# A change to a kernel

A Trainium2 kernel in raw Bass. Each change is traced through the code before it is run; then its result is given, and at the end why.

## The inputs

From the reference program:

~~~python
D_MODEL = 1024
BATCH = 1
SEQ = 512
DEPTH = 1
CHUNK = 64
Q_BLOCK = 128
FOX_HEADS = D_MODEL // 128
FOX_HD = 64
FOX_W = FOX_HEADS * FOX_HD
ML_HEADS = 4
ML_HD = D_MODEL // 8
ML_W = ML_HEADS * ML_HD
CONV_K = 4
N_MEM = 256
X_HEADS = 4
X_HD = D_MODEL // X_HEADS
D_FF = 4 * D_MODEL
N_BRANCH = 2
EPS = 1e-6
SPLIT_SIZES = (FOX_W, FOX_W, FOX_W, FOX_HEADS,
               2 * ML_W, ML_W, ML_W, ML_HEADS, ML_HEADS,
               N_BRANCH * D_MODEL)
IN_WIDTH = sum(SPLIT_SIZES)
SPLIT_POINTS = tuple(int(s) for s in np.cumsum(SPLIT_SIZES)[:-1])
kernel_name = "hybrid_fox_mlstm_gated_trunk"
_drawn_inputs = setup_inputs
def setup_inputs(seed: int = 0) -> dict:
    key = jax.random.key(seed)
    ks = jax.random.split(key, 32)
    f32 = jnp.float32
    def nrm(k, shape, fan_in):
        return jax.random.normal(k, shape, f32) * (fan_in ** -0.5)
    def gain(k, shape):
        return 1.0 + 0.02 * jax.random.normal(k, shape, f32)
    return {
        "x": jax.random.normal(ks[0], (BATCH, SEQ, D_MODEL), f32),
        "mem": jax.random.normal(ks[1], (BATCH, N_MEM, D_MODEL), f32),
        "norm_mix": gain(ks[2], (DEPTH, D_MODEL)),
        "norm_xattn": gain(ks[3], (DEPTH, D_MODEL)),
        "norm_mem": gain(ks[4], (DEPTH, D_MODEL)),
        "norm_mlp": gain(ks[5], (DEPTH, D_MODEL)),
        "w_in": nrm(ks[6], (DEPTH, D_MODEL, IN_WIDTH), D_MODEL),
        "b_fox_f": jax.random.uniform(ks[7], (DEPTH, FOX_HEADS), f32, 2.0, 5.0),
        "b_mlstm_i": 0.1 * jax.random.normal(ks[8], (DEPTH, ML_HEADS), f32),
        "b_mlstm_f": jax.random.uniform(ks[9], (DEPTH, ML_HEADS), f32, 3.0, 6.0),
        "b_gate": 0.01 * jax.random.normal(ks[10], (DEPTH, N_BRANCH * D_MODEL), f32),
        "conv_w": nrm(ks[11], (DEPTH, CONV_K, 2 * ML_W), CONV_K),
        "conv_b": 0.01 * jax.random.normal(ks[12], (DEPTH, 2 * ML_W), f32),
        "mlstm_norm": gain(ks[13], (DEPTH, ML_W)),
        "w_up_fox": nrm(ks[14], (DEPTH, FOX_W, D_MODEL), FOX_W),
        "w_up_mlstm": nrm(ks[15], (DEPTH, ML_W, D_MODEL), ML_W),
        "w_mix_out": nrm(ks[16], (DEPTH, D_MODEL, D_MODEL), D_MODEL),
        "w_xq": nrm(ks[17], (DEPTH, D_MODEL, D_MODEL), D_MODEL),
        "w_xkv": nrm(ks[18], (DEPTH, D_MODEL, 2 * D_MODEL), D_MODEL),
        "w_xo": nrm(ks[19], (DEPTH, D_MODEL, D_MODEL), D_MODEL),
        "w_mlp_in": nrm(ks[20], (DEPTH, D_MODEL, D_FF), D_MODEL),
        "w_mlp_out": nrm(ks[21], (DEPTH, D_FF, D_MODEL), D_FF),
        "norm_final": gain(ks[22], (D_MODEL,)),
    }
def setup_inputs(seed=0):
    import zlib
    import numpy as np
    out = dict(_drawn_inputs(seed))
    spreads = {}
    factors = {'norm_mix': 4.647,
     'norm_xattn': 8.0,
     'norm_mem': 8.0,
     'norm_mlp': 9.179,
     'b_mlstm_i': 64.0,
     'b_gate': 8.0,
     'conv_b': 24.327,
     'mlstm_norm': 8.0,
     'norm_final': 22.46}
    for name, (base, spread) in spreads.items():
        noise = np.random.default_rng([zlib.crc32(name.encode()), seed]).standard_normal(out[name].shape)
        drawn = base * np.exp(spread * noise) if base else spread * noise
        out[name] = __import__('jax').numpy.asarray(drawn.astype(out[name].dtype))
    for name, factor in factors.items():
        out[name] = (out[name] * factor).astype(out[name].dtype)
    return out
~~~

## The kernel

This version passes the check below. Parts that the changes do not touch are left out, as marked.

~~~python
from contextlib import ExitStack
import concourse.bass as bass
from concourse import mybir
F32 = mybir.dt.float32
F32R = mybir.dt.float32r
BF16 = mybir.dt.bfloat16
I32 = mybir.dt.int32
ALU = mybir.AluOpType
ACT = mybir.ActivationFunctionType
AX_X = mybir.AxisListType.X
P = 128
TOK = 512
NT = TOK // P
DM = 1024
KT = DM // P
FF = 4 * DM
MEM = 256
FOX_HEADS, FOX_HD = 8, 64
ML_HEADS, ML_HD = 4, 128
X_HEADS, X_HD = 4, 256
HALF_W = 512
# ... lines 22 to 33 left out
PRODUCTS = 7
SUM_OF = ((0, 0), (1, 1), (0, 1), (0, 1), (1, 1), (0, 0), (1, 0))
CHAIN = (0, 1, 0, 1, 0, 2, 0)
READ_BEFORE = {2: 0, 3: 1, 4: 2, 6: 4}
ADDED_BEFORE = {3: 2, 4: 1, 5: 0, 0: 5, 1: 4, 2: 3, 6: 6}
LAST_TILES = (0, 2, 1, 3)
# ... lines 40 to 47 stand in the diff
KB = 1024
ALIGN = 512
def make_units():
    u = [
        ("fox_v", "w_in", 0, KT, C_FV, NT),
        ("fox_q", "w_in", 0, KT, C_FQ, 4),
# ... lines 54 to 56 left out
        ("ml_v", "w_in", 0, KT, C_MV, NT),
# ... lines 58 to 84 left out
UNITS = make_units()
UNIT = {u[0]: n for n, u in enumerate(UNITS)}
# ... lines 87 to 110 left out
HALVES = make_halves()
# ... lines 112 to 128 left out
    for n, (name, w, row0, nk, col0, _) in enumerate(UNITS):
# ... lines 130 to 156 left out
LOTS, LOT_OF, FREED, SUM_NO = make_lots()
# ... lines 158 to 166 left out
def make_steps():
    steps = []
    at = {}
    def before(h, *what):
        at.setdefault(h, ([], []))[0].extend(what)
    def after(h, *what):
        at.setdefault(h, ([], []))[1].extend(what)
# ... lines 174 to 177 left out
    after(1, ("norm_turn", 1), ("norm_split", 1), ("norm", 2))
    after(2, ("norm_turn", 2), ("norm_split", 2), ("norm", 3))
    after(4, ("norm_turn", 3), ("norm_split", 3), ("split_weights", 4), ("split_weights", 5))
    before(first("fox_q") + 2, ("parameters", 0))
    before(first("fox_q") + 4, ("gates", 0))
    after(first("fox_q") + 4, ("gate_rows", 0))
# ... lines 184 to 218 stand in the diff
        w += 4 if h < ML_HEADS - 1 else 5
        before(w, ("ml_turn", h))
        if h < ML_HEADS - 1:
            after(w, ("ml_split", h))
        else:
            before(w, ("ml_split", h))
    for m in range(4):
        after(first("up_fox1") + m, ("merge_split", m))
    for m in range(4, KT):
        after(first("up_ml1") + m - 4, ("merge_split", m))
    h = first("mix0")
    for i in range(MEM // P):
        after(h + 2 * i + 2, ("norm", NT + i))
        after(h + 2 * i + 4, ("norm_turn", NT + i), ("norm_split", NT + i))
    for unit, n0, last in (("mix1", NT + 2, 5), ("x_out1", 2 * NT + 2, 6)):
        n = UNIT[unit]
        for i in range(NT):
            g = group_end(n, i) - 1
            after(group_end(n - 1, i) - 1, ("norm_first", n0 + i))
            after(g, ("norm", n0 + i))
            after(g + (last if i == NT - 1 else 4 if i == NT - 2 and unit == "x_out1" else 2), ("norm_turn", n0 + i), ("norm_split", n0 + i))
    after(first("x_out0") + 2, ("root_table", 0))
    n = UNIT[f"mlp_out{LAST}"]
    t0 = 3 * NT + 2
    for i, (m, q) in enumerate(((1, 3), (1, 4), (1, 4), (0, 5))):
        after(HALF_AT[(n, m, q)], ("norm_first", t0 + i))
    for i, (m, q) in enumerate(((0, 5), (0, 6))):
        after(HALF_AT[(n, m, q)], ("norm", t0 + i))
    after(len(HALVES) - 4, *[(step, t0 + i) for i in range(2) for step in ("norm_root", "norm_scale")])
    after(len(HALVES) - 3, ("norm", t0 + 2))
    after(len(HALVES) - 2, ("norm_root", t0 + 2))
    after(len(HALVES) - 1, ("norm_second", t0 + 3), ("norm", t0 + 3), ("norm_scale", t0 + 2), ("norm_root", t0 + 3),
          ("norm_scale", t0 + 3))
    for v in range(4 * (LAST + 1)):
        n, j = UNIT[f"mlp_in{v // 2}"], 2 * (v % 2) + 1
        after(group_end(n, j) - 1 + (1 if v % 4 < 3 else 0), ("act_sums", v))
    hx = first("x_q1")
    for h in range(X_HEADS):
        after(first("x_q0") + 2 * h, ("key_halves", h))
    for t in range(N_X):
        w = hx + (0, 2, 4, 6, 8, 10, 11, 13)[t]
        before(w + 2, ("turn", X0 + t))
# ... lines 261 to 326 left out
def trunk(nc, x, mem, norm_mix, norm_xattn, norm_mem, norm_mlp, w_in, b_fox_f, b_mlstm_i, b_mlstm_f,
# ... lines 328 to 332 left out
    with ExitStack() as ctx:
        def sem(name):
            return ctx.enter_context(nc.semaphore(name))
        def sb(name, shape, dt=F32):
            return ctx.enter_context(nc.sbuf_tensor(name, shape, dt))
        ident = sb("ident", [P, P])
        ident_b = sb("ident_b", [P, P], BF16)
        hide_b = sb("hide_b", [P, P], BF16)
        rows = FOX_HEADS + ML_HEADS
        pick = sb("pick", [P, rows], F32R)
        pick_row = sb("pick_row", [P, 16])
        n_param = CONV_K * KT + KT + 2 * KT + ML_HEADS
        param_rows = sb("param_rows", [n_param, P])
        param = sb("param", [P, n_param])
# ... lines 347 to 350 left out
        bias16 = sb("bias16", [P, 16])
        gate16 = sb("gate16", [P, NT, 16])
        w16_both = sb("w16_both", [P, KT, 48], F32R)
        soft16 = sb("soft16", [P, 3, NT, rows])
        late = sb("late", [P, 2])
        c_tile = sb("c_tile", [P, NT, rows])
        c_all = sb("c_all", [P, NT, rows])
        stat = sb("stat", [P, 2, 8])
        first_sum, first_mean = sb("first_sum", [P, NT]), sb("first_mean", [P, NT])
        second_sum = sb("second_sum", [P, 1])
        gain_rows = sb("gain_rows", [KT, P])
        gain_col = sb("gain_col", [P, KT])
        first_bias = sb("first_bias", [P, NT])
# ... lines 364 to 371 stand in the diff
        ml_stat = sb("ml_stat", [P, 10, NT])
        s0 = -(-nc.sbuf_base // ALIGN) * ALIGN
        a0 = s0 + 73 * KB
        def at(name, kb, shape, dt=F32):
            return nc.alloc_sbuf_tensor_at(name, shape, dt, offset=a0 + int(kb * KB))
        stage = [at(f"stage{i}", -73 + 8 * i, [P, LOT, HALF_W]) for i in range(STAGES)]
        stage.append(at(f"stage{STAGES}", 72, [P, LOT, HALF_W]))
        prob_b = at("prob_b", -57, [P, 2, TOK])
        decay = at("decay", -53, [P, P * NT * (NT + 1) // 2], F32R)
# ... lines 381 to 383 left out
        fq_hi, fk_hi = at("fq_hi", 0, [P, PAIRS, TOK], F32R), at("fk_hi", 8, [P, PAIRS, TOK], F32R)
        fq_lo, fk_lo = at("fq_lo", 70.5, [P, PAIRS, TOK], F32R), at("fk_lo", 78.5, [P, PAIRS, TOK], F32R)
        fox_v = at("fox_v", 16, [P, NT, HALF_W])
        ml_q, ml_k, ml_v = (at(n, 24 + 8 * i, [P, 4, TOK]) for i, n in enumerate(("ml_q", "ml_k", "ml_v")))
        yf_hi, yf_lo = at("yf_hi", 0, [P, 4, TOK], F32R), at("yf_lo", 8, [P, 4, TOK], F32R)
        ym_hi, ym_lo = at("ym_hi", 24, [P, 4, TOK], F32R), at("ym_lo", 32, [P, 4, TOK], F32R)
        prob = at("prob", 48, [P, 2, TOK])
        prob_t = at("prob_t", 52, [P, 2, TOK])
        dwt = at("dwt", 56, [P, TOK])
# ... lines 393 to 397 left out
        ml_h = at("ml_h", 66.25, [P, ML_HD * NT])
        ml_h2 = at("ml_h2", 68.25, [P, ML_HD * NT])
# ... lines 400 to 430 left out
        two = [ctx.enter_context(nc.psum_tensor(f"bank{2 * i}", [P, 2, 512], F32)) for i in range(4)]
        bank = [two[i // 2][:, i % 2, :] for i in range(8)]
# ... lines 433 to 458 left out
        s_fscore, s_fpeak, s_fexp, s_fprob = sem("s_fscore"), sem("s_fpeak"), sem("s_fexp"), sem("s_fprob")
        s_fturn, s_fpt, s_fvalue = sem("s_fturn"), sem("s_fpt"), sem("s_fvalue")
        s_score, s_peak, s_exp, s_prob = sem("s_score"), sem("s_peak"), sem("s_exp"), sem("s_prob")
        s_pturn, s_pt, s_value = sem("s_pturn"), sem("s_pt"), sem("s_value")
# ... lines 463 to 466 left out
        s_mdecay = sem("s_mdecay")
# ... lines 468 to 485 left out
            eng.wait_ge(s_taken[g % 2], g // 2 + 1)
        def group_done(eng, g):
            n = max(i for i in range(len(UNITS)) if GROUP0[i] <= g)
            eng.wait_ge(s_half, group_end(n, g - GROUP0[n]))
        def unit_done(eng, name):
# ... lines 491 to 498 stand in the diff
        def stage_pair(pair):
            lot, e, _ = LOT_OF[pair]
            return stage[LOTS[lot][3]][:, 2 * e:2 * e + 2, :]
        def lot_landed(eng, lot):
            eng.wait_ge(s_lot[LOTS[lot][3]], 16 * LOADS[lot])
# ... lines 504 to 509 left out
        def decay_at(i):
            return P * i * (i + 1) // 2
        def decay_tile(i, j):
            return decay[:, decay_at(i) + P * j:decay_at(i) + P * j + P]
# ... lines 514 to 527 left out
        def norm_columns(n):
            return (slice(HALF_W, DM), slice(0, HALF_W)) if n >= n_norm else (slice(0, HALF_W), slice(HALF_W, DM))
# ... lines 530 to 554 left out
        def _(sp):
# ... lines 556 to 559 left out
            for lot, (n, c, half, buf) in enumerate(LOTS):
                _, w, row0, nk, col0, _ = UNITS[n]
# ... lines 562 to 570 left out
                elif buf == 2:
                    sp.wait_ge(s_score, X0 + N_X)
# ... lines 573 to 582 left out
                if lot == 1:
                    load_x(2)
                    load_x(3)
                    row = 0
                    for v in (conv_w.rearrange("j (c p) -> (j c) p", p=P), conv_b.rearrange("(c p) -> c p", p=P),
                              b_gate.rearrange("(c p) -> c p", p=P), mlstm_norm.rearrange("(c p) -> c p", p=P)):
                        sp.dma_start(param_rows[row:row + v.shape[0], :], v).then_inc(s_param, 16)
# ... lines 590 to 598 left out
        def _(pool):
# ... lines 600 to 652 left out
            pool.wait_ge(s_value, X0)
            pool.wait_ge(s_hm, ML_HEADS)
            pool.dma_start(h_tok[:], x.rearrange("(i p) n -> p i n", p=P)).then_inc(s_residual, 16)
            pool.wait_ge(s_yml, ML_HEADS)
            pool.dma_start(mem_tok[:], mem.rearrange("(i p) n -> p i n", p=P)).then_inc(s_mem, 16)
            pool.wait_ge(s_merl, KT)
            def load_row(row, gains, s):
                pool.dma_start(row[:], gains.partition_broadcast(P)).then_inc(s, 16)
# ... lines 661 to 667 left out
            for i in range(NT):
                n, tile = n_norm + i, LAST_TILES[i]
                row, s_row, loads = norm_gains(n)
# ... lines 671 to 675 left out
                pool.tensor_tensor(first, first, row[:, c], ALU.mult).then_inc(s_weighed, 1)
        @block.scalar
        def _(act):
# ... lines 679 to 699 left out
            def take(g):
# ... lines 701 to 706 left out
                if k == "fox_q":
                    act.activation(fq_hi[:, j, :], b[:], ACT.Copy, scale=FOX_HD ** -0.5).then_inc(s_qhigh, 1)
                elif k == "fox_k":
                    copy(fk_hi[:, j, :], b[:]).then_inc(s_qhigh, 1)
                elif k == "fox_v":
                    copy(fox_v[:, j, :], b[:]).then_inc(free, 1)
                elif k == "ml_v":
                    copy(ml_v[:, j, :], b[:]).then_inc(free, 1)
                elif k in ("conv_q", "conv_k"):
# ... lines 716 to 724 left out
                    act.activation(conv_acc[:, c % 2, :], b[:], ACT.Identity, scale=conv_taps[:, c, 3:4],
                                   bias=conv_bias[:, c:c + 1]).then_inc(free, 1)
                elif k == "ml_o":
                    act.activation(ml_th[:, j, :], b[:], ACT.Tanh, scale=0.5).then_inc(free, 1)
                elif k in ("gate_fox", "gate_ml"):
# ... lines 730 to 735 left out
                    col = t + (KT if k == "gate_ml" else 0)
                    act.wait_ge(s_prep, 1)
                    act.activation(dst, b[:], ACT.Tanh, scale=0.5, bias=gate_bias[:, col:col + 1]).then_inc(free, 1)
# ... lines 739 to 774 left out
            def root_seed(n):
# ... lines 776 to 781 left out
                act.activation(st[:, 5:6], st[:, 0:1], ACT.Sqrt, scale=1.0 / DM,
                               bias=eps[:] if n < NT else first_bias[:, i:i + 1]).then_inc(s_seed, 1)
            def norm_first(n):
# ... lines 785 to 792 left out
                if stage_no == 1:
                    act.wait_ge(s_score, X0 + N_X)
# ... lines 795 to 806 left out
            def result_half(n):
# ... lines 808 to 814 left out
                if n == n_norm + NT - 1:
                    row = P * LAST_TILES[NT - 1]
                    act.wait_ge(s_result[1], NT)
                    act.dma_start(out[row:row + P, c], result[:, n % 2, c]).then_inc(s_out[n % 2], 16)
# ... lines 819 to 821 left out
            for step, n in steps:
# ... lines 823 to 857 left out
                elif step == "gate_turn":
                    act.wait_ge(s_gabs, 1)
                    act.activation(soft16[:, 1], soft16[:, 0], ACT.Exp, scale=-1.0).then_inc(s_gexp, 1)
                    act.wait_ge(s_gexp, 1)
                    act.activation(soft16[:, 2], soft16[:, 1], ACT.Ln, bias=1.0).then_inc(s_gln, 1)
                elif step == "decay":
                    for i, j in DECAY_TILES:
                        if i == j:
                            act.wait_ge(s_rows, 2)
                        else:
# ... lines 868 to 894 stand in the diff
                        act.wait_ge(s_pturn, n - 1)
                    for e in range(2):
                        ins = act.activation(x_prob[:, n % 2, e, :], bank[2 + n % 2][:, MEM * e:MEM * (e + 1)], ACT.Exp,
# ... lines 898 to 904 stand in the diff
                    else:
                        act.wait_ge(s_fvalue, N_FOX)
                    copy(prob_t[:, n % 2, 0:keys], bank[4][:, 0:keys]).then_inc(s_pt, 1)
                elif step == "turned":
                    h, u = (n - X0) // 2, n % 2
                    act.wait_ge(s_pturn, n + 1)
# ... lines 911 to 920 stand in the diff
                elif step == "ml_split":
                    act.wait_ge(s_mgate, n + 1)
                    act.activation(ym_hi[:, n, :], ml_h2[:], ACT.Copy, scale=ml_gain[:, n:n + 1]).then_inc(s_ymh, 1)
                elif step == "merge_split":
                    if n == 0:
# ... lines 926 to 935 left out
        def _(dve):
            links = [0]
            def link(ins):
                links[0] += 1
                ins.then_inc(s_chain, 1)
                dve.wait_ge(s_chain, links[0])
            def inverse_root(dst, half, tmp):
                link(dve.tensor_scalar(dst.bitcast(I32), half.bitcast(I32), -0.5, SEED, ALU.mult, ALU.add))
                for trip in range(3):
                    if dst.shape[1] == 1:
                        link(dve.scalar_tensor_tensor(tmp, dst, half, dst, ALU.mult, ALU.mult))
                    else:
                        link(dve.tensor_tensor(tmp, dst, dst, ALU.mult))
                        link(dve.tensor_tensor(tmp, tmp, half, ALU.mult))
                    link(dve.scalar_tensor_tensor(dst, tmp, 1.5, dst, ALU.add, ALU.mult))
            def root_of(n, dst, half, tmp, done=None):
                dve.wait_ge(s_seed, seeds(n))
                link(dve.reciprocal(dst, stat[:, n % 2, 5:6]))
                link(dve.scalar_tensor_tensor(tmp, dst, half, dst, ALU.mult, ALU.mult))
                ins = dve.scalar_tensor_tensor(dst, tmp, 1.5, dst, ALU.add, ALU.mult)
# ... lines 956 to 958 left out
                else:
                    link(ins)
            def half_mean_square(half, squares, width):
                link(dve.tensor_scalar(half, squares, -0.5 / width, -0.5 * EPS, ALU.mult, ALU.add))
            def low_weights(pair):
# ... lines 964 to 969 left out
                for d in range(2):
                    ins = dve.scalar_tensor_tensor(w_lo[:, r + d, :], stage_pair(pair)[:, d, :], gain_of(pair, d),
# ... lines 972 to 989 left out
            def fold(i):
# ... lines 991 to 994 left out
                before = ADDED_BEFORE[q]
                if before < q:
                    dve.wait_ge(s_fold, folds(r, before, m))
                elif r > 0:
                    dve.wait_ge(s_fold, folds(r - 1, before, m))
# ... lines 1000 to 1002 left out
                if i == len(HALVES) - 2:
                    dve.tensor_tensor(dst[:, 0:EDGE], src[:, 0:EDGE], dst[:, 0:EDGE], ALU.add).then_inc(s_edge, 1)
# ... lines 1005 to 1008 left out
                dve.tensor_tensor(dst, src, dst, ALU.add).then_inc(s_fold, 1)
                if r == LAST and (q, m) == (5, 0):
                    dve.wait_ge(s_fold, folds(LAST - 1, 6, 1))
                    dst, src = (v[:, 1, EDGE:HALF_W] for v in (quarter(1, 0), two[1 + CHAIN[4]]))
                    dve.tensor_tensor(dst, src, dst, ALU.add).then_inc(s_edge_sum, 1)
            def act_sums(v):
# ... lines 1015 to 1018 left out
                dve.tensor_tensor(a22, a21, a22, ALU.add).then_inc(s_asum, 1)
# ... lines 1020 to 1032 left out
            def take(g):
# ... lines 1034 to 1036 left out
                if k == "fox_q":
                    dve.wait_ge(s_qhigh, j + 1)
                    dve.scalar_tensor_tensor(fq_lo[:, j, :], b[:], FOX_HD ** -0.5, fq_hi[:, j, :].bitcast(F32),
                                             ALU.mult, ALU.subtract).then_inc(free, 1)
                elif k == "fox_k":
                    dve.wait_ge(s_qhigh, PAIRS + j + 1)
                    dve.tensor_tensor(fk_lo[:, j, :], b[:], fk_hi[:, j, :].bitcast(F32), ALU.subtract)\
                       .then_inc(free, 1)
                elif k in ("conv_q", "conv_k"):
# ... lines 1046 to 1048 left out
                    for q in range(CONV_K - 1):
                        ins = dve.scalar_tensor_tensor(acc, u[:, q:q + TOK], conv_taps[:, c, q:q + 1], acc,
# ... lines 1051 to 1070 left out
                elif k == "x_q":
                    t = 4 * order(n) + j
                    dve.wait_ge(s_xqhigh, t + 1)
                    dve.scalar_tensor_tensor(x_q_lo[:, t, :], b[:], X_HD ** -0.5, x_q[:, t, :].bitcast(F32),
                                             ALU.mult, ALU.subtract).then_inc(free, 1)
# ... lines 1076 to 1080 left out
                elif k in ("mix", "x_out"):
# ... lines 1082 to 1088 left out
                    dve.tensor_tensor(dst, b[:], dst, ALU.add).then_inc(free, 1)
# ... lines 1090 to 1117 left out
            def norm_first(n):
# ... lines 1119 to 1124 left out
                elif i == NT - 1:
                    dve.wait_ge(s_first_sum, n - NT - 1)
                    half_mean_square(first_mean[:], first_sum[:], DM)
                    dve.tensor_scalar(first_bias[:], first_mean[:], -2.0, None, ALU.mult).then_inc(s_bias, NT)
# ... lines 1129 to 1134 left out
            def norm_scale(n):
# ... lines 1136 to 1141 left out
                row, s_row, loads = norm_gains(n)
# ... lines 1143 to 1146 left out
                for c in norm_columns(n)[n // n_norm:]:
                    dve.scalar_tensor_tensor(dst[:, n % 2, c], norm_source(n)[:, c], st[:, 2:3], row[:, c],
                                             ALU.mult, ALU.mult).then_inc(done, 1)
# ... lines 1150 to 1153 left out
            for step, n in steps:
# ... lines 1155 to 1178 left out
                elif step == "parameters":
                    dve.wait_ge(s_pturned, 1)
                    dve.tensor_scalar(param[:], bank[6][:, 0:n_param], 0.5, None, ALU.mult).then_inc(s_prep, 1)
# ... lines 1182 to 1184 left out
                    link(dve.tensor_tensor(w16[:], w16[:], gain_col[:].unsqueeze(2).to_broadcast([P, KT, 16]), ALU.mult))
                    link(dve.tensor_copy(w16_hi, w16[:]))
# ... lines 1187 to 1189 left out
                elif step == "gate_turn":
                    dve.wait_ge(s_gturn, 1)
                    b16 = bias16[:].unsqueeze(1).to_broadcast([P, NT, 16])
                    link(dve.tensor_tensor(gate16[:], bank[7][:, 0:16 * NT].rearrange("p (i g) -> p i g", g=16),
                                           b16, ALU.add))
                    f = gate16[:, :, 0:rows]
                    dve.scalar_tensor_tensor(soft16[:, 0], f, -1.0, f, ALU.mult, ALU.max).then_inc(s_gabs, 1)
                    dve.wait_ge(s_gln, 1)
                    link(dve.tensor_scalar(soft16[:, 1], f, -1.0, 0.0, ALU.mult, ALU.max))
                    dve.wait_ge(s_const, N_CONST)
                    link(dve.tensor_tensor(forget[:, 0:NT, 0:rows], soft16[:, 1], soft16[:, 2], ALU.add))
                    dve.tensor_copy(enter[:, :, FOX_HEADS:rows], gate16[:, :, rows:16]).then_inc(s_forget, 1)
                elif step == "decay":
                    dve.wait_ge(s_rows, 1)
                    link(dve.tensor_copy(late[:], bank[4][:, 0:2]))
                    dve.tensor_scalar(bank[3][0:64, P:2 * P], bank[3][0:64, 0:P], late[0:64, 0:1], None, ALU.add)\
                       .then_inc(s_late, 1)
                    dve.tensor_scalar(bank[3][0:32, 2 * P:3 * P], bank[3][0:32, 0:P], late[0:32, 1:2], None, ALU.add)\
# ... lines 1208 to 1213 left out
                    dve.tensor_copy(decay[64:P, :], decay[0:64, :].bitcast(F32)).then_inc(s_dlow, 1)
                    dve.wait_ge(s_sums, 1)
                    link(dve.tensor_scalar(c_tile[:], bank[6][:, 0:NT * rows].rearrange("p (i g) -> p i g", i=NT),
                                           -1.0, None, ALU.mult))
                    link(dve.tensor_scalar(c_all[:], bank[6][:, 64:64 + NT * rows].rearrange("p (i g) -> p i g", i=NT),
# ... lines 1219 to 1233 stand in the diff
                    dve.tensor_reduce(x_peak[:, i2, :], bank[2 + i2][:].rearrange("p (e m) -> p e m", e=2), AX_X,
                                      ALU.max, negate=True).then_inc(s_peak, 1)
                    dve.wait_ge(s_exp, n + 1)
                    link(dve.reciprocal(x_inv[:, i2, :], x_total[:, i2, :]))
                    for e in range(2):
                        p = x_prob[:, i2, e, :]
# ... lines 1240 to 1260 stand in the diff
                    dve.wait_ge(s_pt, n + 1)
                    dve.tensor_tensor(x_prob_lo[:, h, :, tok],
                                      bank[4 + n % 2][:].rearrange("p (k t) -> p k t", k=2),
                                      x_prob_t[:, h, :, tok].bitcast(F32), ALU.subtract).then_inc(s_pt_low, 1)
                elif step == "fox_split":
                    dve.wait_ge(s_yfh, n + 1)
                    dve.tensor_tensor(yf_lo[:, n, :], bank[6 + n % 2][:], yf_hi[:, n, :].bitcast(F32), ALU.subtract)\
# ... lines 1268 to 1280 stand in the diff
                       .then_inc(s_numer, 1)
                elif step == "ml_squares":
                    dve.wait_ge(s_numer, n + 1)
                    if n > 0:
                        dve.wait_ge(s_yml, n)
                    link(dve.tensor_tensor(g3, h3, h3, ALU.mult))
                    link(dve.tensor_reduce(ml_stat[:, 4, :], g3, AX_X, ALU.add))
                elif step == "ml_norm":
                    half_mean_square(ml_stat[:, 7, :], ml_stat[:, 4, :], ML_HD)
                    inverse_root(ml_stat[:, 6, :], ml_stat[:, 7, :], ml_stat[:, 8, :])
                    dve.tensor_tensor(h3, h3, ml_stat[:, 6, :].unsqueeze(2).to_broadcast([P, NT, ML_HD]), ALU.mult)\
                       .then_inc(s_hm, 1)
                elif step == "ml_split":
                    dve.wait_ge(s_mturn, n + 1)
                    dve.scalar_tensor_tensor(ml_h2[:], ml_th[:, n, :], 1.0, bank[6 + n % 2][:], ALU.add, ALU.mult)\
                       .then_inc(s_mgate, 1)
                    dve.wait_ge(s_ymh, n + 1)
                    dve.scalar_tensor_tensor(ym_lo[:, n, :], ml_h2[:], ml_gain[:, n:n + 1],
                                             ym_hi[:, n, :].bitcast(F32), ALU.mult, ALU.subtract).then_inc(s_yml, 1)
                elif step == "merge_split":
                    dve.wait_ge(s_merh, n + 1)
                    dve.scalar_tensor_tensor(act1_lo[:, n, :], gate_f[:, n, :], 0.5, act1_hi[:, n, :].bitcast(F32),
                                             ALU.mult, ALU.subtract).then_inc(s_merl, 1)
                elif step == "key_halves":
                    t = slice(2 * n, 2 * n + 2)
# ... lines 1306 to 1314 left out
        def _(pe):
# ... lines 1316 to 1320 left out
            def source_ready(n, k, end):
# ... lines 1322 to 1330 left out
                elif k % 4 == 0:
                    tiles = {"mem_k": NT + 2, "mem_v": NT + 2, "x_q": 2 * NT + 2, "mlp_in": n_norm}.get(name, NT)
                    if name == "mlp_in" and end < TOK:
                        tiles -= 2
                    pe.wait_ge(s_nlow, 2 * tiles - 1 + k // 4)
            def half(i):
                n, j, c, col, end = HALVES[i]
# ... lines 1338 to 1342 left out
                for k in range(4 * c, 4 * c + 4):
# ... lines 1344 to 1352 left out
                    if by_tokens(n):
                        still = [(a[:, k, P * j:P * j + P]) for a in (hi, hi, lo)]
                        moving = [(w[:, r, col:end]) for w in (w_hi, w_lo, w_hi)]
                    else:
                        still = [(w[:, r, P * j:P * j + P]) for w in (w_hi, w_hi, w_lo)]
                        moving = [(a[:, k, col:end]) for a in (hi, lo, hi)]
# ... lines 1359 to 1362 left out
            def product(i):
                n, m, q, col, end = HALVES[i]
# ... lines 1365 to 1423 left out
            def decays():
# ... lines 1425 to 1433 left out
                        ins = pe.matmul(bank[4][:, 1:2], from_tile[2], minus1[:, 0:1], start=False, stop=True)
                    ins.then_inc(s_rows, 1)
                pe.matmul(bank[6][:, 0:NT * rows], upto[:], forget[:, 0:NT, 0:rows], start=True, stop=True)
                for u in range(NT):
                    ins = pe.matmul(bank[6][:, 64 + rows * u:64 + NT * rows], (ones if u else upto)[:],
# ... lines 1439 to 1504 stand in the diff
                    n = UNIT[f"x_q{h // 2}"]
                    taken(pe, GROUP0[n] + 2 * (h % 2) + 1)
                    taken(pe, GROUP0[n] + 2 * (h % 2))
                    pe.wait_ge(s_nlow, 2 * (2 * NT + 2))
                pe.wait_ge(s_exp, t - 1)
                if u == 0:
                    pe.wait_ge(s_klow, h + 1)
                for e in range(2):
                    tok = slice(P * (2 * u + e), P * (2 * u + e) + P)
                    for d in range(2):
                        hi, lo = (v[:, 2 * h + d, tok] for v in (x_q, x_q_lo))
                        k_hi, k_lo = mem_k[:, 2 * h + d, :], mem_k_lo[:, 2 * h + d, :]
                        for q, (still, moving) in enumerate(((hi, k_hi), (hi, k_lo), (lo, k_hi))):
                            ins = pe.matmul(bank[2 + t % 2][:, MEM * e:MEM * (e + 1)], still, moving,
                                            start=(d == 0 and q == 0), stop=(d == 1 and q == 2))
                ins.then_inc(s_score, 1)
            def turn(t):
                pe.wait_ge(s_prob, t + 1)
# ... lines 1523 to 1529 stand in the diff
                    if t >= X0 + 2:
                        pe.wait_ge(s_pt_low, t - X0 - 1)
                    for e in range(2):
                        for j in range(MEM // P):
                            ins = pe.transpose(bank[4 + t % 2][:, P * (2 * j + e):P * (2 * j + e) + P],
# ... lines 1535 to 1541 stand in the diff
                else:
# ... lines 1543 to 1551 stand in the diff
                for i in range(NT):
                    ins = pe.transpose(bank[6 + h % 2][:, P * i:P * i + P], ml_h[:, P * i:P * i + P], ident[:])
                ins.then_inc(s_mturn, 1)
            def x_values(h):
                pe.wait_ge(s_pt_low, 2 * (h + 1))
# ... lines 1557 to 1561 left out
                if h == X_HEADS - 1:
                    pe.wait_ge(s_exp, X0 + N_X)
                for d in range(2):
                    col = X_HD * h + P * d
                    for j in range(MEM // P):
                        v, v_lo = mem_v[:, j, col:col + P], mem_v_lo[j][:, col:col + P]
                        p, p_lo = (m[:, h, j, :] for m in (x_prob_t, x_prob_lo))
                        for q, (still, moving) in enumerate(((v, p), (v, p_lo), (v_lo, p))):
                            ins = pe.matmul(x_bank(h, d)[:], still, moving, start=(j == 0 and q == 0),
# ... lines 1571 to 1573 left out
            for _ in range(WARM_UP[0]):
# ... lines 1575 to 1578 left out
            for _ in range(WARM_UP[1]):
# ... lines 1580 to 1637 left out
~~~

## The check

Each version is built for the chip and then run in the instruction-level simulator with its race detector on. The run must end, and the outputs must be finite and agree with the reference within bounds. A version can fail by a data race, a semaphore race, a deadlock, NaN or inf, wrong values, a read of memory that it has not written, or a refusal by the build. The simulator fills memory that was never written with NaN and refuses most reads of bytes that still belong to an earlier tile. The race detector takes semaphore waits and drains, with what follows from them, as order. Queue order serves between TensorE's matmuls and transposes, except in the row-tile case below; on another engine it does not order a compute instruction's write after an earlier compute instruction's read, whatever the distance. It also counts as data races, when nothing orders them, two engines on one PSUM bank and 32-partition quadrant, reads included; two matmuls from different row tiles of one tiling mode into one bank and quadrant; and two Pool instructions in which different Q7 cores both read or both write the same 16 partitions, the cores being counted from each operand's start partition. A wait on an engine's compute instruction covers its earlier compute instructions. Most reads of SBUF or PSUM bytes last written under another tensor's name are refused, padding included.

## Change 1, to the kernel above

~~~diff
--- before.py
+++ after.py
@@ -40,8 +40,10 @@
 PRODUCT = ((0, 0), (1, 0), (2, 0), (4, 2), (3, 1), (5, 3), (6, 0))
 SUMMED = {1: (1, 0), 4: (2, 1), 2: (2, 0), 6: (3, 0)}
 PAIRS = FOX_HEADS // 2
-N_FOX = PAIRS * NT
-N_ML = ML_HEADS * NT
+FOX_TASKS = (((0, 0), (1, P)), ((2, 0),), ((3, 0),))
+N_FOX = PAIRS * len(FOX_TASKS)
+ML_TASKS = FOX_TASKS
+N_ML = ML_HEADS * len(ML_TASKS)
 N_X = X_HEADS * NT // 2
 X0 = N_ML
 DECAY_TILES = [(i, j) for i in range(NT) for j in range(i)] + [(i, i) for i in range(NT)]
@@ -184,35 +186,36 @@
     before(first("fox_k") - 2, ("gate_turn", 0))
     before(first("conv_q") - 4, ("decay", 0))
     h0 = first("conv_q") - 1
-    pair_at = [h0 + 2 * t for t in range(N_FOX)]
+    pair_at = [h0 + 8 * t // 3 for t in range(N_FOX)]
+    pair_at += [pair_at[-1] + v for v in (3, 5, 7)]
     for t in range(N_FOX):
-        before(pair_at[t] + 4, ("pair_turn", t))
+        before(pair_at[t + 2], ("pair_turn", t))
     for t in range(N_FOX):
-        before(pair_at[t] + 6, ("pair_values", t))
+        before(pair_at[t + 3], ("pair_values", t))
     for t in range(N_FOX):
         before(pair_at[t], ("pair_scores", t))
         after(pair_at[t], ("pair_exp", t))
         after(pair_at[t] + 1, ("pair_norm", t))
     for t in range(N_FOX):
-        after(pair_at[t] + 4, ("pair_turned", t))
-    place = [pair_at[-1] + 6 + t for t in range(X0)]
+        after(pair_at[t + 2], ("pair_turned", t))
+    place = [pair_at[-1] - 1 + 4 * t // 3 for t in range(X0 + 4)]
     for t in range(X0):
-        before(place[t] + 4, ("values", t))
+        before(place[t + 4], ("values", t))
     for t in range(X0):
-        before(place[t] + 2, ("turn", t))
+        before(place[t + 2], ("turn", t))
     for t in range(X0):
         before(place[t], ("scores", t))
         after(place[t], ("probs", t))
     for t in range(X0):
-        after(place[t] + 2, ("turned", t))
+        after(place[t + 2], ("turned", t))
     for c in range(KT):
         g = group_end(UNIT["conv_q" if c < 4 else "conv_k"], c % 4) - 1
         after(g + 1, ("conv_tanh", c))
         after(g + 2, ("conv_silu", c))
     for p in range(PAIRS):
-        after(pair_at[NT * p + NT - 1] + 6, ("fox_split", p))
+        after(pair_at[len(FOX_TASKS) * (p + 1) + 2], ("fox_split", p))
     for h in range(ML_HEADS):
-        w = place[NT * h + NT - 1] + 4
+        w = place[len(ML_TASKS) * (h + 1) + 3]
         after(w, ("ml_quotient", h))
         after(w + (2 if h == 1 else 1), ("ml_squares", h))
         after(w + 2, ("ml_norm", h))
@@ -364,8 +367,9 @@
         eps = sb("eps", [P, 1])
         peak = sb("peak", [P, 2])
         x_peak, x_total, x_inv = (sb(v, [P, 2, 2]) for v in ("x_peak", "x_total", "x_inv"))
-        pair_total = sb("pair_total", [P, 2, 2])
+        pair_total = sb("pair_total", [P, 2, 2, 2])
         inv = sb("inv", [P, 2])
+        pair_peak, pair_inv = sb("pair_peak", [P, 2, 2]), sb("pair_inv", [P, 2, 2])
         ml_m = sb("ml_m", [P, 2, 4])
         ml_top = sb("ml_top", [P, ML_HEADS, NT])
         ml_den = sb("ml_den", [P, ML_HEADS, NT])
@@ -491,8 +495,13 @@
             n = UNIT[name]
             eng.wait_ge(s_half, group_end(n, UNITS[n][5] - 1))
         def task(t):
-            h, i = t // NT, t % NT
-            return h, i, P * (i + 1)
+            return t // len(ML_TASKS), ML_TASKS[t % len(ML_TASKS)]
+        def columns(parts):
+            return [slice(c, c + P * (i + 1)) for i, c in parts]
+        def fox_task(t):
+            return t // len(FOX_TASKS), FOX_TASKS[t % len(FOX_TASKS)]
+        def fox_columns(t):
+            return columns(fox_task(t)[1])
         def bank_of(g):
             j = g - GROUP0[UNIT["mlp_in0"]]
             return bank[6 + j % 2 if j in (2, 3) else g % 2]
@@ -868,27 +877,29 @@
                             act.wait_ge(s_late, 2)
                         copy(decay_tile(i, j)[0:rows, :], decay_sums(i, j)).then_inc(s_dhigh, 1)
                 elif step == "pair_exp":
-                    keys = P * (n % NT + 1)
                     act.wait_ge(s_fpeak, n + 1)
                     if n >= 2:
                         act.wait_ge(s_fturn, n - 1)
                     for d in range(2):
-                        act.activation((prob, prob_b)[n % 2][:, d, 0:keys], bank[2 + d][:, 0:keys], ACT.Exp,
-                                       bias=peak[:, d:d + 1],
-                                       accum_out=pair_total[:, n % 2, d:d + 1]).then_inc(s_fexp, 1)
+                        for e, c in enumerate(fox_columns(n)):
+                            ins = act.activation((prob, prob_b)[n % 2][:, d, c], bank[2 + d][:, c], ACT.Exp,
+                                                 bias=pair_peak[:, e, d:d + 1],
+                                                 accum_out=pair_total[:, n % 2, e, d:d + 1])
+                        ins.then_inc(s_fexp, 1)
                 elif step == "pair_turned":
-                    keys = P * (n % NT + 1)
+                    keys = fox_columns(n)[-1].stop
                     act.wait_ge(s_fturn, n + 1)
                     if n >= 1:
                         act.wait_ge(s_fvalue, n)
                     copy(prob_t[:, :, 0:keys], two[2][:, :, 0:keys]).then_inc(s_fpt, 1)
                 elif step == "probs" and n < X0:
-                    _, _, keys = task(n)
                     act.wait_ge(s_peak, n + 1)
                     if n >= 1:
                         act.wait_ge(s_prob, n)
-                    act.activation(dwt[:, 0:keys], bank[2 + n % 2][:, 0:keys], ACT.Exp,
-                                   bias=ml_m[:, n % 2, 1:2]).then_inc(s_exp, 1)
+                    for e, c in enumerate(columns(task(n)[1])):
+                        ins = act.activation(dwt[:, c], bank[2 + n % 2][:, c], ACT.Exp,
+                                             bias=ml_m[:, n % 2, 2 + e:3 + e])
+                    ins.then_inc(s_exp, 1)
                 elif step == "probs":
                     act.wait_ge(s_peak, n + 1)
                     if n - X0 >= 2:
@@ -898,7 +909,7 @@
                                              bias=x_peak[:, n % 2, e:e + 1], accum_out=x_total[:, n % 2, e:e + 1])
                     ins.then_inc(s_exp, 1)
                 elif step == "turned" and n < X0:
-                    _, _, keys = task(n)
+                    keys = columns(task(n)[1])[-1].stop
                     act.wait_ge(s_pturn, n + 1)
                     if n >= 2:
                         act.wait_ge(s_value, n - 1)
@@ -911,10 +922,10 @@
                     copy(x_prob_t[:, h, :, 2 * P * u:2 * P * (u + 1)],
                          bank[4 + n % 2][:].rearrange("p (k t) -> p k t", k=2)).then_inc(s_pt, 1)
                 elif step == "fox_split":
-                    act.wait_ge(s_fvalue, NT * (n + 1))
+                    act.wait_ge(s_fvalue, len(FOX_TASKS) * (n + 1))
                     copy(yf_hi[:, n, :], bank[6 + n % 2][:]).then_inc(s_yfh, 1)
                 elif step == "ml_quotient":
-                    act.wait_ge(s_prob, NT * (n + 1))
+                    act.wait_ge(s_prob, len(ML_TASKS) * (n + 1))
                     if n > 0:
                         act.wait_ge(s_hm, n)
                     act.activation(ml_stat[:, 0, :], ml_top[:, n, :], ACT.Exp, scale=-1.0).then_inc(s_emt, 1)
@@ -1219,15 +1230,18 @@
                                            -1.0, None, ALU.mult))
                 elif step == "pair_exp":
                     dve.wait_ge(s_fscore, n + 1)
-                    dve.tensor_reduce(peak[:], two[1][:, :, 0:P * (n % NT + 1)], AX_X, ALU.max, negate=True)\
-                       .then_inc(s_fpeak, 1)
+                    for e, c in enumerate(fox_columns(n)):
+                        ins = dve.tensor_reduce(pair_peak[:, e, :], two[1][:, :, c], AX_X, ALU.max, negate=True)
+                    ins.then_inc(s_fpeak, 1)
                 elif step == "pair_norm":
-                    keys = P * (n % NT + 1)
+                    parts = fox_columns(n)
                     dve.wait_ge(s_fexp, 2 * (n + 1))
-                    link(dve.reciprocal(inv[:], pair_total[:, n % 2]))
+                    link(dve.reciprocal(pair_inv[:, 0:len(parts), :], pair_total[:, n % 2, 0:len(parts), :]))
                     for d in range(2):
-                        p = (prob, prob_b)[n % 2][:, d, 0:keys]
-                        dve.tensor_scalar(p, p, inv[:, d:d + 1], None, ALU.mult).then_inc(s_fprob, 1)
+                        for e, c in enumerate(parts):
+                            p = (prob, prob_b)[n % 2][:, d, c]
+                            ins = dve.tensor_scalar(p, p, pair_inv[:, e, d:d + 1], None, ALU.mult)
+                        ins.then_inc(s_fprob, 1)
                 elif step == "probs" and n >= X0:
                     i2 = n % 2
                     dve.wait_ge(s_score, n + 1)
@@ -1240,21 +1254,24 @@
                         ins = dve.tensor_scalar(p, p, x_inv[:, i2, e:e + 1], None, ALU.mult)
                     ins.then_inc(s_prob, 1)
                 elif step == "probs":
-                    h, i, keys = task(n)
-                    i2, row = n % 2, FOX_HEADS + task(n)[0]
+                    h, parts = task(n)
+                    m, i2, row = len(parts), n % 2, FOX_HEADS + h
+                    tiles = slice(parts[0][0], parts[0][0] + m)
                     dve.wait_ge(s_mdecay, n + 1)
-                    link(dve.tensor_reduce(ml_m[:, i2, 0:1], bank[2 + i2][:, 0:keys], AX_X, ALU.max))
-                    link(dve.scalar_tensor_tensor(ml_top[:, h, i:i + 1], ml_m[:, i2, 0:1], c_tile[:, i, row:row + 1],
-                                                  c_all[:, i, row:row + 1], ALU.add, ALU.max))
-                    dve.tensor_tensor(ml_m[:, i2, 1:2], c_tile[:, i, row:row + 1], ml_top[:, h, i:i + 1],
+                    for e, c in enumerate(columns(parts)):
+                        link(dve.tensor_reduce(ml_m[:, i2, e:e + 1], bank[2 + i2][:, c], AX_X, ALU.max))
+                    link(dve.tensor_tensor(ml_m[:, i2, 2:2 + m], ml_m[:, i2, 0:m], c_tile[:, tiles, row], ALU.add))
+                    link(dve.tensor_tensor(ml_top[:, h, tiles], ml_m[:, i2, 2:2 + m], c_all[:, tiles, row], ALU.max))
+                    dve.tensor_tensor(ml_m[:, i2, 2:2 + m], c_tile[:, tiles, row], ml_top[:, h, tiles],
                                       ALU.subtract).then_inc(s_peak, 1)
                     dve.wait_ge(s_exp, n + 1)
                     if n >= 2:
                         dve.wait_ge(s_pturn, n - 1)
                     dve.wait_ge(s_score, n + 1)
-                    dve.tensor_tensor_reduce(prob[:, i2, 0:keys], bank[5][:, 0:keys], dwt[:, 0:keys],
-                                             ML_HD ** -0.5, 0.0, ALU.mult, ALU.add,
-                                             ml_den[:, h, i:i + 1]).then_inc(s_prob, 1)
+                    for (i, _), c in zip(parts, columns(parts)):
+                        ins = dve.tensor_tensor_reduce(prob[:, i2, c], bank[5][:, c], dwt[:, c], ML_HD ** -0.5, 0.0,
+                                                       ALU.mult, ALU.add, ml_den[:, h, i:i + 1])
+                    ins.then_inc(s_prob, 1)
                 elif step == "turned" and n >= X0:
                     t = n - X0
                     h, tok = t // 2, slice(2 * P * (n % 2), 2 * P * (n % 2 + 1))
@@ -1268,13 +1285,13 @@
                        .then_inc(s_yfl, 1)
                 elif step == "ml_quotient":
                     num = bank[6 + n % 2][:].rearrange("p (i e) -> p i e", i=NT)
-                    dve.wait_ge(s_prob, NT * (n + 1))
+                    dve.wait_ge(s_prob, len(ML_TASKS) * (n + 1))
                     dve.wait_ge(s_emt, n + 1)
                     link(dve.scalar_tensor_tensor(ml_stat[:, 1, :], ml_den[:, n, :], -1.0, ml_den[:, n, :],
                                                   ALU.mult, ALU.max))
                     link(dve.tensor_tensor(ml_stat[:, 2, :], ml_stat[:, 1, :], ml_stat[:, 0, :], ALU.max))
                     link(dve.reciprocal(ml_stat[:, 3, :], ml_stat[:, 2, :]))
-                    dve.wait_ge(s_value, NT * (n + 1))
+                    dve.wait_ge(s_value, len(ML_TASKS) * (n + 1))
                     if n > 0:
                         dve.wait_ge(s_mturn, n)
                     dve.tensor_tensor(h3, num, ml_stat[:, 3, :].unsqueeze(2).to_broadcast([P, NT, ML_HD]), ALU.mult)\
@@ -1439,66 +1456,72 @@
                                     forget[:, 0:NT - u, 0:rows], start=(u == 0), stop=(u == NT - 1))
                 ins.then_inc(s_sums, 1)
             def pair_scores(t):
-                p, i = t // NT, t % NT
-                keys, tok = P * (i + 1), slice(P * i, P * i + P)
-                cols = slice(decay_at(i), decay_at(i) + keys)
+                p, parts = fox_task(t)
                 if t == 0:
                     pe.wait_ge(s_dlow, len(DECAY_TILES) + 1)
-                if i == 0:
+                if t % len(FOX_TASKS) == 0:
                     taken(pe, GROUP0[UNIT["fox_k"]] + p)
                 if t >= 1:
                     pe.wait_ge(s_fexp, 2 * t)
-                for q in range(4):
+                for (i, at_col), c in zip(parts, fox_columns(t)):
+                    keys, tok = P * (i + 1), slice(P * i, P * i + P)
+                    cols = slice(decay_at(i), decay_at(i) + keys)
+                    for q in range(4):
+                        for d in range(2):
+                            r = slice(FOX_HD * d, FOX_HD * d + FOX_HD)
+                            still = pick[r, 2 * p + d:2 * p + d + 1].to_broadcast([FOX_HD, P]) if q == 3 else (fq_hi, fq_hi, fq_lo)[q][r, p, tok]
+                            moving = decay[r, cols] if q == 3 else (fk_hi, fk_lo, fk_hi)[q][r, p, 0:keys]
+                            pe.matmul(bank[2 + d][:, c], still, moving, start=(q == 0), stop=False)
                     for d in range(2):
-                        r = slice(FOX_HD * d, FOX_HD * d + FOX_HD)
-                        still = pick[r, 2 * p + d:2 * p + d + 1].to_broadcast([FOX_HD, P]) if q == 3 else (fq_hi, fq_hi, fq_lo)[q][r, p, tok]
-                        moving = decay[r, cols] if q == 3 else (fk_hi, fk_lo, fk_hi)[q][r, p, 0:keys]
-                        pe.matmul(bank[2 + d][:, 0:keys], still, moving, start=(q == 0), stop=False)
-                for d in range(2):
-                    ins = pe.matmul(bank[2 + d][:, P * i:keys], ident_b[:], hide_b[:], start=False, stop=True)
+                        ins = pe.matmul(bank[2 + d][:, at_col + P * i:c.stop], ident_b[:], hide_b[:], start=False,
+                                        stop=True)
                 ins.then_inc(s_fscore, 1)
             def pair_turn(t):
-                i = t % NT
                 pe.wait_ge(s_fprob, 2 * (t + 1))
                 if t >= 1:
                     pe.wait_ge(s_fpt, t)
                 for d in range(2):
-                    for j in range(i + 1):
+                    for j in range(fox_columns(t)[-1].stop // P):
                         ins = pe.transpose(bank[4 + d][:, P * j:P * j + P], (prob, prob_b)[t % 2][:, d, P * j:P * j + P],
                                            ident[:])
                 ins.then_inc(s_fturn, 1)
             def pair_values(t):
-                p, i = t // NT, t % NT
+                p, parts = fox_task(t)
                 pe.wait_ge(s_fpt, t + 1)
                 if t == 0:
                     taken(pe, GROUP0[UNIT["fox_v"] + 1] - 1)
                     taken(pe, GROUP0[UNIT["fox_v"] + 1] - 2)
                 if p >= 2:
                     pe.wait_ge(s_yfl, p - 1)
-                for j in range(i + 1):
-                    for d in range(2):
-                        r, col = FOX_HD * d, FOX_HD * (2 * p + d)
-                        ins = pe.matmul(bank[6 + p % 2][r:r + FOX_HD, P * i:P * i + P],
-                                        fox_v[:, j, col:col + FOX_HD], prob_t[:, d, P * j:P * j + P],
-                                        start=(j == 0), stop=(j == i))
+                for i, at_col in parts:
+                    for j in range(i + 1):
+                        for d in range(2):
+                            r, col, c = FOX_HD * d, FOX_HD * (2 * p + d), at_col + P * j
+                            ins = pe.matmul(bank[6 + p % 2][r:r + FOX_HD, P * i:P * i + P],
+                                            fox_v[:, j, col:col + FOX_HD], prob_t[:, d, c:c + P],
+                                            start=(j == 0), stop=(j == i))
                 ins.then_inc(s_fvalue, 1)
             def scores(t):
-                h, i, keys = task(t)
+                h, parts = task(t)
                 s = bank[2 + t % 2]
-                cols = slice(decay_at(i), decay_at(i) + keys)
                 if t == 0:
                     pe.wait_ge(s_silu, KT)
                     pe.wait_ge(s_fpt, N_FOX)
                     pe.wait_ge(s_fexp, 2 * N_FOX)
                 if t >= 2:
                     pe.wait_ge(s_exp, t - 1)
-                pe.matmul(s[:, 0:keys], pick[:, FOX_HEADS + h:FOX_HEADS + h + 1].to_broadcast([P, P]), decay[:, cols],
-                          start=True, stop=False)
-                pe.matmul(s[:, P * i:keys], ident_b[:], hide_b[:], start=False, stop=True).then_inc(s_mdecay, 1)
+                for (i, _), c in zip(parts, columns(parts)):
+                    cols = slice(decay_at(i), decay_at(i) + P * (i + 1))
+                    pe.matmul(s[:, c], pick[:, FOX_HEADS + h:FOX_HEADS + h + 1].to_broadcast([P, P]), decay[:, cols],
+                              start=True, stop=False)
+                    ins = pe.matmul(s[:, c.stop - P:c.stop], ident_b[:], hide_b[:], start=False, stop=True)
+                ins.then_inc(s_mdecay, 1)
                 if t >= 1:
                     pe.wait_ge(s_prob, t)
-                pe.matmul(bank[5][:, 0:keys], ml_q[:, h, P * i:P * i + P], ml_k[:, h, 0:keys], start=True, stop=True)\
-                  .then_inc(s_score, 1)
+                for (i, _), c in zip(parts, columns(parts)):
+                    ins = pe.matmul(bank[5][:, c], ml_q[:, h, P * i:P * i + P], ml_k[:, h, 0:P * (i + 1)], start=True,
+                                    stop=True)
+                ins.then_inc(s_score, 1)
             def x_scores(t):
                 h, u = (t - X0) // 2, t % 2
                 if u == 0:
@@ -1523,7 +1546,7 @@
                 if t < X0:
                     if t >= 1:
                         pe.wait_ge(s_pt, t)
-                    for j in range(task(t)[2] // P):
+                    for j in range(columns(task(t)[1])[-1].stop // P):
                         ins = pe.transpose(bank[4][:, P * j:P * j + P], prob[:, t % 2, P * j:P * j + P], ident[:])
                 else:
                     pe.wait_ge(s_pt, t - 1)
@@ -1535,7 +1558,7 @@
                                                x_prob[:, t % 2, e, P * j:P * j + P], ident[:])
                 ins.then_inc(s_pturn, 1)
             def values(t):
-                h, i, _ = task(t)
+                h, parts = task(t)
                 pe.wait_ge(s_pt, t + 1)
                 if h < 2:
                     pe.wait_ge(s_yfl, 3 + h)
@@ -1543,9 +1566,11 @@
                     pe.wait_ge(s_mgate, h - 1)
                 taken(pe, GROUP0[UNIT["ml_v"] + 1] - 1)
                 taken(pe, GROUP0[UNIT["ml_v"] + 1] - 2)
-                for j in range(i + 1):
-                    ins = pe.matmul(bank[6 + h % 2][:, P * i:P * i + P], prob_t[:, t % 2, P * j:P * j + P],
-                                    ml_v[:, j, ML_HD * h:ML_HD * (h + 1)], start=(j == 0), stop=(j == i))
+                for i, at_col in parts:
+                    for j in range(i + 1):
+                        c = at_col + P * j
+                        ins = pe.matmul(bank[6 + h % 2][:, P * i:P * i + P], prob_t[:, t % 2, c:c + P],
+                                        ml_v[:, j, ML_HD * h:ML_HD * (h + 1)], start=(j == 0), stop=(j == i))
                 ins.then_inc(s_value, 1)
             def ml_turn(h):
                 pe.wait_ge(s_hm, h + 1)
~~~

### Trace

1. Hunks in order.
- Constants: `FOX_TASKS` packs query tiles 0 and 1 into one task at columns 0 and 128. `N_FOX` and `N_ML` go from 16 to 12, so `X0` = 12.
- `make_steps`: `pair_at` and `place` get new spacing and tail entries. The turn, values, split and `w` positions index them.
- SBUF: `pair_total` doubles; `pair_peak` and `pair_inv` are new, 16 bytes per partition each.
- Helpers: `task`, `columns`, `fox_task`, `fox_columns`.
- ScalarE: exp per part in both phases, copy widths, and waits in units of 3.
- VectorE: reduce, reciprocal, scale and mLSTM statistics per part.
- TensorE: scores, transposes and values per part on banks 2-7.

2. Columns. Task 0 gives `slice(0,128)` for i=0 and `slice(128,384)` for i=1. Task 1 gives 0:384 for i=2, and task 2 gives 0:512 for i=3. All fit `[P, 2, TOK]` buffers and one 512-column bank. The three tasks cover tiles 0-3 once per head.

3. Fox positions relative to h0: 8t//3 gives 0,2,5,8,10,13,16,18,21,24,26,29. The tail list is built before it is appended, giving 32,34,36. Length is 15. The largest indices are `t + 3` = 14 and `3*(p+1)+2` = 14, so neither overruns.

4. Can the fox order deadlock? At `pair_at[k]` TensorE runs turn k-2, values k-3, scores k.
- Turn k-2 needs `s_fprob` 2(k-1), set after `pair_at[k-2]+1`. The gaps are at least 2, so this comes earlier.
- Values k-3 need `s_fpt` k-2, copied after `pair_at[k-1]`.
- ScalarE's `pair_exp` k needs `s_fturn` k-1, issued at the same boundary before it. Its `pair_turned` k-2 needs `s_fvalue` k-2, also already issued.
- First trip k=2: turn 0, then scores 2. Middle k=6: turn 4, values 3, scores 6; values 3 has p=1 and needs no `s_yfl`. Values 6 (p=2, at `pair_at[9]`=24) wait `s_yfl` 1 from the split at `pair_at[5]`=13. Last: turn 11 at 34, values 11 at 36, split 3 after 36.
No wait points forward.

5. Does a second `start=True` in one bank destroy part 0's sum? In `pair_scores` the part loop is outermost: part 0 runs q=0..3 and its hide matmul before part 1 starts. The Trainium skill's PSUM page says `first_mm` clears bits over the bank and quadrants, not data. Part 0 receives no further accumulation, so its data stand. The same holds in `scores`, and in `pair_values`, where d=0 and d=1 occupy quadrants 0-1 and 2-3. Hide columns are 0:128 and 256:384, each part's diagonal block. Row tiles d=0 and d=1 still go to separate banks 2 and 3.

6. Is single-buffered `pair_peak` overwritten while ScalarE reads it? The reduce of n+1 waits `s_fscore` n+2; those scores first waited `s_fexp` 2(n+1), incremented after the last part of each d. Closed. `pair_total[:, n % 2]` is rewritten at n+2 after `s_fturn` n+1, which follows `s_fprob` and hence the reciprocal.

7. `pair_inv` is single too, and VectorE queue order does not protect an earlier read. The reciprocal of n+1 waits `s_fexp` 2(n+2). ScalarE gets there after `s_fpeak` n+2, from a VectorE reduce queued after all scales of n (norm n at `pair_at[n]+1`, before `pair_at[n+1]`). That wait covers the earlier scales. Only entries `0:len(parts)` are read, and each was written by the exps of that task, so no unwritten statistic is read.

8. Transposes and values: task 0 turns three blocks, exactly the 384 columns written by exp and scaled in place. Values use `c = at_col + P * j`: 0 for i=0; 128 and 256 for i=1. Each matches the transposed block of its query tile, and `prob_t` is copied to `keys` = 384.

9. Handover. `place` is h0+35 plus 0,1,2,4,5,6,8,9,10,12,13,14,16,17,18,20. `scores(0)` at 35 now precedes `pair_values(11)` at 36.
- Is bank 5 or bank 2 still in use? `pe.wait_ge(s_fpt, N_FOX)` and `pe.wait_ge(s_fexp, 2 * N_FOX)` close that. The copy of task 11 is issued after 34 and needs only `s_fvalue` 11, from values 10 at 34. No cycle.
- Is `prob_t` overwritten before values 11 read it? ScalarE's first mLSTM copy waits `s_fvalue` N_FOX, in the visible `else` branch.
- Is `prob` overwritten before turn 10 reads it? VectorE's first mLSTM write waits `s_score` 1, which covers earlier TensorE work.
- At 36 TensorE runs values 11, then scores 1, whose `s_prob` 1 comes from the step after 35. VectorE and ScalarE then run probs 1 before split 3. Closed.

10. mLSTM order at `place[k]`: values k-4, turn k-2, scores k, with the needed copies and products one or more places earlier. `scores(t)` waits `s_exp` t-1 for its bank and `s_prob` t for bank 5. `place` has 16 entries; `t + 4` reaches 15.

11. mLSTM statistics. Task 0 uses tiles 0:2. The two reduces fill `ml_m` columns 0 and 1; columns 2:4 become max + c, from which `ml_top` is formed, and then c - `ml_top`. Shapes are `[P, m]`. Every intermediate is linked, so both the reads and the in-place rewrite are ordered. ScalarE reads `2 + e` after `s_peak`; reuse of the slot two tasks later follows VectorE's own `s_exp` n+1 wait. The formula is the old one. The product loop writes disjoint `prob` columns and `ml_den[:, h, i:i + 1]`, one increment at the end. `dwt` is rewritten only after `s_prob` n.

12. Head ends: `w` = `place[3h+6]` = h0+43+4h, the old value 36+4h+7. The last values of head h run before that place, so the `s_value` 3(h+1) wait is met. `ml_turn h` is at 47+4h. `ml_split h` is queued there before quotient h+1. Values of head h+2 begin at `place[3h+10]` = 48+4h and wait `s_mgate` h+1, issued by then. Bank 6/7 reuse by heads 0 and 1 waits `s_yfl` 3 and 4, after splits at 29 and 36.

13. Overlays and cross phase. `yf_hi[:, p]` lies over `fq_hi[:, p]`; split p waits all three values of pair p, so its scores have been read. `ym_hi[:, h]` over `ml_q[:, h]` closes likewise through `s_mgate`. `X0` = 12 keeps parity for cross attention, and the printed `s_score`, `s_exp`, `s_pt` waits of cross attention and Pool's `s_value` wait derive from `X0`.

14. SBUF grows by 48 bytes before padding, with s0 rounded to 512; the total cannot be formed because alias offsets are left out. Uses of these names in the omitted lines cannot be checked either. New operands are fp32 slices from partition 0 on VectorE and ScalarE, with at most one PSUM tensor input each, as the Trainium skill's PSUM page requires.

15. Nothing printed fails. The riskiest new access is scores 0 into bank 5 ahead of values 11, closed by `pe.wait_ge(s_fpt, N_FOX)`; next is part 1's `start=True` beside finished part 0. The forecast is a pass, with the remaining doubt in unseen constants.

Verdict before the run: it passes the check (chance of passing: 88 in 100).

### Result

The version passed the check.

## Why change 1 passed

A near version deadlocked:

~~~text
DeadlockException: Deadlock detected!
simulate(): machine quiescent with 43 timeline(s) still parked — deadlock:
  core 0 I-176: parked on SemWait { wait: SyncWait { sync_type: semaphore, id: 123, ant_name: Some("s_low"), wait_mode: sem_ge_imm, wait_value: Some(44), wait_reg: None }, receive_overhead_ns: 0 }
  core 0 I-2690: parked on SemWait { wait: SyncWait { sync_type: semaphore, id: 170, ant_name: Some("s_emt"), wait_mode: sem_ge_imm, wait_value: Some(4), wait_reg: None }, receive_overhead_ns: 7 }
[cut]
~~~

From that version to this one:

~~~diff
--- before.py
+++ after.py
@@ -926,5 +926,5 @@
                     copy(yf_hi[:, n, :], bank[6 + n % 2][:]).then_inc(s_yfh, 1)
                 elif step == "ml_quotient":
-                    act.wait_ge(s_prob, NT * (n + 1))
+                    act.wait_ge(s_prob, len(ML_TASKS) * (n + 1))
                     if n > 0:
                         act.wait_ge(s_hm, n)
~~~

The place most easily broken is the last `ml_quotient` on ScalarE. After the packing, each head has three tasks, so the mLSTM steps increment `s_prob` 12 times, not 16. The line that keeps it right is `act.wait_ge(s_prob, len(ML_TASKS) * (n + 1))`: 3, 6, 9, 12. For head n the last product is issued at `place[3n + 2]`, before the quotient at `place[3n + 6]`.

The near version kept `NT * (n + 1)` on ScalarE: 4, 8, 12, 16. The first three are reached before their quotients, so only n=3 stops. `s_prob` 16 would need the products of four cross-attention tasks, which VectorE has queued after its own `ml_quotient` 3. That step waits `dve.wait_ge(s_emt, n + 1)`, which is 4, and ScalarE raises `s_emt` to 4 only after its `s_prob` wait. The message shows VectorE's half: I-2690 is parked on `s_emt` with value 4. I-176, on `s_low` 44, is likely the sync engine's wait before it reloads a `stage` buffer, stalled behind VectorE.

The deciding rule comes from the code: a wait value must be reached by increments that do not depend on anything the waiter issues after that wait. The message agrees with the cycle; ScalarE's own wait on `s_prob` is not among the lines printed.

On a chip. No chip run of this version is shown, and a pass in the simulator leaves that open.

The trace in hindsight. The forecast was right, but the deciding wait was only summarised, in step 1's "waits in units of 3". Step 12 tests `s_value` 3(h+1) at the head ends and never `s_prob` or `s_emt`, the pair on which the near version stopped.

Two false steps. Step 9 says that the copy of task 11 "needs only `s_fvalue` 11"; it also waits for `s_fturn` 12, from turn 11 at 34, so the order still holds. The other is step 12, "`ml_turn h` is at 47+4h". That holds for h = 0 to 2; `w += 4 if h < ML_HEADS - 1 else 5` puts h=3 at h0+60, not 59, with its split queued at that same place on the other engines. The pass does not depend on either.

Step 14 left open the space total and the uses in left-out lines; the pass settles both for this run.

To carry over. When a change alters how many tasks feed a counting semaphore, recompute every wait on it on every engine, and test the last trip against the total increments issued before the waiter can block their producer.
